# HGRN2 core: intra-chunk attention moved from 64-token pieces to 128-token blocks, with the matching mask, attention tiles and output accumulation

A Trainium2 kernel in Tile, reviewed for correctness before it was run.

## The reference

~~~python
import math
import jax, jax.numpy as jnp
from jax import lax
import numpy as np
D_MODEL = 1024
BATCH = 1
SEQ = 1024
DEPTH = 2
N_EVEN = (DEPTH + 1) // 2
N_ODD = DEPTH // 2
D_FF = 4 * D_MODEL
NORM_EPS = 1e-5
SSD_WIDTH = D_MODEL
SSD_HEAD_DIM = 64
SSD_HEADS = SSD_WIDTH // SSD_HEAD_DIM
SSD_GROUPS = 2
SSD_STATE = 128
SSD_CONV = 4
SSD_CHUNK = 128
SSD_XBC = SSD_WIDTH + 2 * SSD_GROUPS * SSD_STATE
SSD_IN = SSD_WIDTH + SSD_XBC + SSD_HEADS
GMLP_WIDTH = D_MODEL
GMLP_GROUPS = 8
GMLP_GROUP_DIM = GMLP_WIDTH // GMLP_GROUPS
GMLP_CHUNK = 128
EVEN_IN = SSD_IN + 2 * GMLP_WIDTH
EVEN_MIX = SSD_WIDTH + GMLP_WIDTH
CONF_WIDTH = D_MODEL
CONF_KERNEL = 31
HGRN_HEADS = 8
HGRN_EXPAND = 128
HGRN_HEAD_V = D_MODEL // HGRN_HEADS
HGRN_K = HGRN_HEADS * HGRN_EXPAND
HGRN_V = HGRN_HEADS * HGRN_HEAD_V
HGRN_CHUNK = 64
ODD_IN = 2 * CONF_WIDTH + 2 * HGRN_K + 2 * HGRN_V
ODD_MIX = CONF_WIDTH + HGRN_V
kernel_name = "hybrid_ssd_gmlp_conformer_hgrn2_trunk"
def rmsnorm(x, g):
    xf = x.astype(jnp.float32)
    y = xf * lax.rsqrt(jnp.mean(xf * xf, axis=-1, keepdims=True) + NORM_EPS)
    return (y * g).astype(x.dtype)
def layernorm(x, g, b):
    xf = x.astype(jnp.float32)
    mu = jnp.mean(xf, axis=-1, keepdims=True)
    var = jnp.mean(jnp.square(xf - mu), axis=-1, keepdims=True)
    return ((xf - mu) * lax.rsqrt(var + NORM_EPS) * g + b).astype(x.dtype)
def causal_depthwise_conv(x, w, b):
    width = w.shape[0]
    xp = jnp.pad(x, ((0, 0), (width - 1, 0), (0, 0)))
    y = lax.conv_general_dilated(xp, w[:, None, :].astype(x.dtype), window_strides=(1,), padding="VALID",
                                 dimension_numbers=("NWC", "WIO", "NWC"), feature_group_count=x.shape[-1])
    return y + b
def ssd_mixer(proj, conv_w, conv_b, dt_bias, a_log, d_skip, norm_g):
    bsz, seqlen, _ = proj.shape
    nc, q = seqlen // SSD_CHUNK, SSD_CHUNK
    g, hpg, p, n = SSD_GROUPS, SSD_HEADS // SSD_GROUPS, SSD_HEAD_DIM, SSD_STATE
    z, xbc, dt = jnp.split(proj, [SSD_WIDTH, SSD_WIDTH + SSD_XBC], axis=-1)
    xbc = jax.nn.silu(causal_depthwise_conv(xbc, conv_w, conv_b))
    xs, bm, cm = jnp.split(xbc, [SSD_WIDTH, SSD_WIDTH + g * n], axis=-1)
    xs = xs.astype(jnp.float32).reshape(bsz, nc, q, g, hpg, p)
    bm = bm.astype(jnp.float32).reshape(bsz, nc, q, g, n)
    cm = cm.astype(jnp.float32).reshape(bsz, nc, q, g, n)
    dt = jax.nn.softplus(dt.astype(jnp.float32).reshape(bsz, nc, q, g, hpg) + dt_bias.reshape(g, hpg))
    a = -jnp.exp(a_log.astype(jnp.float32)).reshape(g, hpg)
    acs = jnp.cumsum(dt * a, axis=2)
    xdt = xs * dt[..., None]
    causal = jnp.tril(jnp.ones((q, q), dtype=bool))
    seg = acs[:, :, :, None] - acs[:, :, None, :]
    lmat = jnp.exp(jnp.where(causal[:, :, None, None], seg, -jnp.inf))
    cb = jnp.einsum("bclgn,bcsgn->bclsg", cm, bm)
    y_diag = jnp.einsum("bclsgj,bcsgjp->bclgjp", cb[..., None] * lmat, xdt)
    decay_to_end = jnp.exp(acs[:, :, -1:] - acs)
    decay_from_start = jnp.exp(acs)
    chunk_decay = jnp.exp(acs[:, :, -1])
    def step(h, inp):
        b_c, c_c, x_c, dte, dfs, cd = inp
        y_off = jnp.einsum("blgn,bgjpn,blgj->blgjp", c_c, h, dfs)
        h = h * cd[..., None, None] + jnp.einsum("blgn,blgj,blgjp->bgjpn", b_c, dte, x_c)
        return h, y_off
    h0 = jnp.zeros((bsz, g, hpg, p, n), jnp.float32)
    sw = lambda t: jnp.moveaxis(t, 1, 0)
    _, y_off = lax.scan(step, h0, (sw(bm), sw(cm), sw(xdt), sw(decay_to_end), sw(decay_from_start), sw(chunk_decay)))
    y = y_diag + jnp.moveaxis(y_off, 0, 1) + d_skip.astype(jnp.float32).reshape(g, hpg)[:, :, None] * xs
    y = y.reshape(bsz, seqlen, SSD_WIDTH) * jax.nn.silu(z.astype(jnp.float32))
    yg = y.reshape(bsz, seqlen, g, SSD_WIDTH // g)
    yg = yg * lax.rsqrt(jnp.mean(yg * yg, axis=-1, keepdims=True) + NORM_EPS)
    return (yg.reshape(bsz, seqlen, SSD_WIDTH) * norm_g).astype(proj.dtype)
def gmlp_mixer(proj, ln_g, ln_b, w_s, b_s):
    bsz, seqlen, _ = proj.shape
    nc, q = seqlen // GMLP_CHUNK, GMLP_CHUNK
    u, v = jnp.split(jax.nn.gelu(proj, approximate=False), 2, axis=-1)
    v = layernorm(v, ln_g, ln_b).reshape(bsz, nc, q, GMLP_GROUPS, GMLP_GROUP_DIM)
    causal = jnp.tril(jnp.ones((q, q), dtype=bool))
    w = jnp.where(causal[None], w_s, 0.0)
    mixed = jnp.einsum("gts,bcsgd->bctgd", w, v) + jnp.transpose(b_s)[:, :, None]
    return (u * mixed.reshape(bsz, seqlen, GMLP_WIDTH)).astype(proj.dtype)
def conformer_conv_mixer(proj, conv_w, conv_b, ln_g, ln_b):
    a, gate = jnp.split(proj, 2, axis=-1)
    h = a * jax.nn.sigmoid(gate)
    h = causal_depthwise_conv(h, conv_w, conv_b)
    return jax.nn.silu(layernorm(h, ln_g, ln_b)).astype(proj.dtype)
def hgrn2_mixer(proj, lower_bound, norm_g):
    bsz, seqlen, _ = proj.shape
    nc, c, h, dk, dv = seqlen // HGRN_CHUNK, HGRN_CHUNK, HGRN_HEADS, HGRN_EXPAND, HGRN_HEAD_V
    qx, fx, ix, gx = jnp.split(proj, [HGRN_K, 2 * HGRN_K, 2 * HGRN_K + HGRN_V], axis=-1)
    fx = fx.astype(jnp.float32).reshape(bsz, nc, c, h, dk)
    lb = lower_bound.reshape(h, dk)
    log_f = jnp.logaddexp(jnp.log(lb), jnp.log1p(-lb) + jax.nn.log_sigmoid(fx))
    k = (1.0 - lb) * jax.nn.sigmoid(-fx)
    qv = qx.astype(jnp.float32).reshape(bsz, nc, c, h, dk) * (dk ** -0.5)
    iv = ix.astype(jnp.float32).reshape(bsz, nc, c, h, dv)
    bcum = jnp.cumsum(log_f, axis=2)
    mid = bcum[:, :, c // 2:c // 2 + 1]
    qg = qv * jnp.exp(bcum - mid)
    kg = k * jnp.exp(mid - bcum)
    causal = jnp.tril(jnp.ones((c, c), dtype=bool))
    att = jnp.where(causal, jnp.einsum("bnthk,bnshk->bnhts", qg, kg), 0.0)
    o_intra = jnp.einsum("bnhts,bnshv->bnthv", att, iv)
    q_dec = qv * jnp.exp(bcum)
    k_dec = k * jnp.exp(bcum[:, :, -1:] - bcum)
    chunk_decay = jnp.exp(bcum[:, :, -1])
    def step(s, inp):
        qd, kd, vc, cd = inp
        o = jnp.einsum("blhk,bhkv->blhv", qd, s)
        s = s * cd[..., None] + jnp.einsum("blhk,blhv->bhkv", kd, vc)
        return s, o
    s0 = jnp.zeros((bsz, h, dk, dv), jnp.float32)
    sw = lambda t: jnp.moveaxis(t, 1, 0)
    _, o_inter = lax.scan(step, s0, (sw(q_dec), sw(k_dec), sw(iv), sw(chunk_decay)))
    o = (o_intra + jnp.moveaxis(o_inter, 0, 1)).reshape(bsz, seqlen, h, dv)
    o = o * lax.rsqrt(jnp.mean(o * o, axis=-1, keepdims=True) + NORM_EPS) * norm_g.reshape(h, dv)
    o = o.reshape(bsz, seqlen, HGRN_V) * jax.nn.silu(gx.astype(jnp.float32))
    return o.astype(proj.dtype)
def setup_inputs(seed: int = 0) -> dict:
    key = jax.random.key(seed)
    ks = iter(jax.random.split(key, 32))
    nrm = lambda shape, scale: jax.random.normal(next(ks), shape, jnp.float32) * scale
    gain = lambda shape: 1.0 + nrm(shape, 0.02)
    dt0 = jnp.exp(jax.random.uniform(next(ks), (N_EVEN, SSD_HEADS), jnp.float32, math.log(1e-3), math.log(1e-1)))
    return {
        "x": nrm((BATCH, SEQ, D_MODEL), 1.0),
        "even_w_in": nrm((N_EVEN, D_MODEL, EVEN_IN), D_MODEL ** -0.5),
        "even_w_out": nrm((N_EVEN, EVEN_MIX, D_MODEL), EVEN_MIX ** -0.5),
        "ssd_conv_w": nrm((N_EVEN, SSD_CONV, SSD_XBC), SSD_CONV ** -0.5),
        "ssd_conv_b": nrm((N_EVEN, SSD_XBC), 0.02),
        "ssd_dt_bias": dt0 + jnp.log(-jnp.expm1(-dt0)),
        "ssd_a_log": jnp.log(jax.random.uniform(next(ks), (N_EVEN, SSD_HEADS), jnp.float32, 1.0, 16.0)),
        "ssd_d": gain((N_EVEN, SSD_HEADS)),
        "ssd_norm_g": gain((N_EVEN, SSD_WIDTH)),
        "gmlp_ln_g": gain((N_EVEN, GMLP_WIDTH)),
        "gmlp_ln_b": nrm((N_EVEN, GMLP_WIDTH), 0.02),
        "gmlp_w_s": nrm((N_EVEN, GMLP_GROUPS, GMLP_CHUNK, GMLP_CHUNK), GMLP_CHUNK ** -0.5),
        "gmlp_b_s": gain((N_EVEN, GMLP_GROUPS, GMLP_CHUNK)),
        "odd_w_in": nrm((N_ODD, D_MODEL, ODD_IN), D_MODEL ** -0.5),
        "odd_w_out": nrm((N_ODD, ODD_MIX, D_MODEL), ODD_MIX ** -0.5),
        "conf_conv_w": nrm((N_ODD, CONF_KERNEL, CONF_WIDTH), CONF_KERNEL ** -0.5),
        "conf_conv_b": nrm((N_ODD, CONF_WIDTH), 0.02),
        "conf_ln_g": gain((N_ODD, CONF_WIDTH)),
        "conf_ln_b": nrm((N_ODD, CONF_WIDTH), 0.02),
        "hgrn_lb_logits": nrm((N_ODD, HGRN_K), 0.1),
        "hgrn_norm_g": gain((N_ODD, HGRN_V)),
        "mix_norm_g": gain((DEPTH, D_MODEL)),
        "ffn_norm_g": gain((DEPTH, D_MODEL)),
        "ffn_w1": nrm((DEPTH, D_MODEL, D_FF), D_MODEL ** -0.5),
        "ffn_w2": nrm((DEPTH, D_FF, D_MODEL), D_FF ** -0.5),
        "final_norm_g": gain((D_MODEL,)),
    }
def reference(x, even_w_in, even_w_out, ssd_conv_w, ssd_conv_b, ssd_dt_bias, ssd_a_log, ssd_d, ssd_norm_g,
              gmlp_ln_g, gmlp_ln_b, gmlp_w_s, gmlp_b_s, odd_w_in, odd_w_out, conf_conv_w, conf_conv_b,
              conf_ln_g, conf_ln_b, hgrn_lb_logits, hgrn_norm_g, mix_norm_g, ffn_norm_g, ffn_w1, ffn_w2,
              final_norm_g):
    lb_all = jnp.cumsum(jax.nn.softmax(hgrn_lb_logits.astype(jnp.float32), axis=0), axis=0)
    lb_all = lb_all - lb_all[:1]
    for layer in range(DEPTH):
        h = rmsnorm(x, mix_norm_g[layer])
        if layer % 2 == 0:
            e = layer // 2
            proj = h @ even_w_in[e]
            ssd_y = ssd_mixer(proj[..., :SSD_IN], ssd_conv_w[e], ssd_conv_b[e], ssd_dt_bias[e],
                              ssd_a_log[e], ssd_d[e], ssd_norm_g[e])
            gmlp_y = gmlp_mixer(proj[..., SSD_IN:], gmlp_ln_g[e], gmlp_ln_b[e], gmlp_w_s[e], gmlp_b_s[e])
            y = jnp.concatenate([ssd_y, gmlp_y], axis=-1) @ even_w_out[e]
        else:
            o = layer // 2
            proj = h @ odd_w_in[o]
            conf_y = conformer_conv_mixer(proj[..., :2 * CONF_WIDTH], conf_conv_w[o], conf_conv_b[o],
                                          conf_ln_g[o], conf_ln_b[o])
            hgrn_y = hgrn2_mixer(proj[..., 2 * CONF_WIDTH:], lb_all[o], hgrn_norm_g[o])
            y = jnp.concatenate([conf_y, hgrn_y], axis=-1) @ odd_w_out[o]
        x = x + y
        h = rmsnorm(x, ffn_norm_g[layer])
        x = x + jnp.square(jax.nn.relu(h @ ffn_w1[layer])) @ ffn_w2[layer]
    return rmsnorm(x, final_norm_g)
_first_inputs = setup_inputs
def setup_inputs(seed=0):
    import zlib
    import numpy as np
    out = dict(_first_inputs(seed))
    spreads = {}
    factors = {'ssd_conv_b': 3.106,
     'ssd_d': 6.889,
     'ssd_norm_g': 4.572,
     'gmlp_ln_g': 8.0,
     'gmlp_ln_b': 8.0,
     'gmlp_b_s': 6.787,
     'conf_conv_b': 6.217,
     'conf_ln_g': 8.0,
     'conf_ln_b': 8.0,
     'hgrn_norm_g': 8.0,
     'final_norm_g': 2.798}
    for name, (base, spread) in spreads.items():
        noise = np.random.default_rng([zlib.crc32(name.encode()), seed]).standard_normal(out[name].shape)
        drawn = base * np.exp(spread * noise) if base else spread * noise
        out[name] = __import__('jax').numpy.asarray(drawn.astype(out[name].dtype))
    for name, factor in factors.items():
        out[name] = (out[name] * factor).astype(out[name].dtype)
    return out
_narrow_inputs = setup_inputs
def setup_inputs(seed=0):
    out = dict(_narrow_inputs(seed))
    wider = {'ssd_d': 4.39,
     'ssd_norm_g': 3.85,
     'gmlp_ln_g': 4.77,
     'gmlp_ln_b': 5.1,
     'gmlp_b_s': 3.87,
     'conf_ln_g': 6.04,
     'conf_ln_b': 6.07,
     'hgrn_norm_g': 7.33,
     'ffn_norm_g': 7.71,
     'final_norm_g': 3.16}
    for name, times in wider.items():
        mean = out[name].mean()
        out[name] = (mean + times * (out[name] - mean)).astype(out[name].dtype)
    return out
_drawn_inputs = setup_inputs
def setup_inputs(seed=0):
    import zlib
    import numpy as np
    out = dict(_drawn_inputs(seed))
    spreads = {}
    factors = {}
    for name, (base, spread) in spreads.items():
        noise = np.random.default_rng([zlib.crc32(name.encode()), seed]).standard_normal(out[name].shape)
        drawn = base * np.exp(spread * noise) if base else spread * noise
        out[name] = __import__('jax').numpy.asarray(drawn.astype(out[name].dtype))
    for name, factor in factors.items():
        out[name] = (out[name] * factor).astype(out[name].dtype)
    return out
~~~

## The kernel before

This version passed the check below.

Parts that the change does not touch are left out, as marked.

~~~python
from collections import deque
import concourse.bass as bass
import concourse.tile as tile
from concourse import mybir
F32 = mybir.dt.float32
F32R = mybir.dt.float32r
BF16 = mybir.dt.bfloat16
U32 = mybir.dt.uint32
AF = mybir.ActivationFunctionType
ALU = mybir.AluOpType
PSUM = bass.MemoryType.PSUM
DRAM = bass.MemoryType.DRAM
P = 128
D = 1024
T = 1024
HALF = 512
NT = 8
EPS = 1e-5
FF = 4096
WB = 1040
VEC = [
    ("mixg0", 8), ("mixg1", 8), ("ffng0", 8), ("ffng1", 8), ("fing", 8),
# ... lines 23 to 25 left out
VOFF, NV = {}, 0
# ... lines 27 to 29 left out
def hs(half):
    return slice(half * HALF, (half + 1) * HALF)
HP = 500
SEGW = (slice(0, 512), slice(512, 768), slice(768, 1024))
SEGS = tuple(slice(i, i + 256) for i in range(0, 1024, 256))
def R(ap):
    return ap.bitcast(F32R)
def bcast_mid(ap, n):
    return ap.unsqueeze(1).broadcast_to([ap.shape[0], n, ap.shape[1]])
def bcast_last(ap, n):
    return ap.unsqueeze(2).broadcast_to([ap.shape[0], ap.shape[1], n])
class Trunk:
# ... lines 42 to 53 left out
    def slot(self, name="s"):
        return self.sp.tile([P, 1024], F32, tag="s", name=self.nm(name))
    def mm_ps(self):
        return self.psA.tile([P, HALF], F32, tag="mm", name=self.nm("mm"))
    def sm_ps(self):
        return self.psB.tile([P, HALF], F32, tag="sm", name=self.nm("sm"))
    def small(self, shape, tag, bufs=2, dt=F32):
        if shape == [P, 256]:
            return self.kp.tile(shape, F32, tag="h2", bufs=self.nh2, name=self.nm(tag))
        if shape == [P, HALF] or shape[1:] == [4, P]:
            sq = tag == "sq"
            t = self.kp.tile([P, HALF], F32, tag=tag if sq else "hs", bufs=self.nsq if sq else self.nhs, name=self.nm(tag))
            return t if len(shape) == 2 else t.rearrange("p (a b) -> p a b", b=P)
        if shape == [P, P]:
            return self.kp.tile(shape, F32, tag="qs", bufs=14, name=self.nm(tag))
        return self.kp.tile(shape, dt, tag=tag, bufs=bufs, name=self.nm(tag))
# ... lines 70 to 75 left out
    def wop(self, name):
        return self.wp.tile([P, WB], F32, tag="wo", bufs=2 * self.nwh, name=self.nm(name))
    def wraw(self, src):
        t = self.wp.tile([P, WB], F32, tag="wr", bufs=self.nwr, name=self.nm("wr"))
# ... lines 80 to 105 left out
    def drain_low(self):
        while self.lows:
            self.lows.popleft()()
    def dense(self, ps, w, acts, r, w0=0, ws=P, first=True, last=True):
        wh, wl = w
        n = len(acts)
        for k, (ah, al) in enumerate(acts):
            c = slice(w0 + k * ws, w0 + k * ws + P)
            mm = self.nc.tensor.matmul
            mm(ps, R(wh[:, c]), R(ah[:, r]), start=(first and k == 0), stop=False)
            mm(ps, R(wh[:, c]), R(al[:, r]), start=False, stop=False)
            mm(ps, R(wl[:, c]), R(ah[:, r]), start=False, stop=(last and k == n - 1))
    def dense_tok(self, ps, ws, acts, t, n):
        r = slice(t * P, (t + 1) * P)
        mm = self.nc.tensor.matmul
        for k, (ah, al) in enumerate(acts):
            wh, wl = ws[k // 4]
            c = slice((k % 4) * n, (k % 4) * n + n)
            mm(ps[:, :n], R(ah[:, r]), R(wh[:, c]), start=(k == 0), stop=False)
            mm(ps[:, :n], R(ah[:, r]), R(wl[:, c]), start=False, stop=False)
            mm(ps[:, :n], R(al[:, r]), R(wh[:, c]), start=False, stop=(k == len(acts) - 1))
    def lnexp(self, after):
        with self.tc.issue_after(after.ins):
            self.nc.scalar.preload_act_table_set("natural_log_exp_and_others")
    def rstd(self, src, out, scale, shape):
        nc = self.nc
        vv = self.small(shape, "rs_v%d" % shape[1])
        tt = self.small(shape, "rs_t%d" % shape[1])
        nc.vector.tensor_scalar(vv, src, scale, EPS, ALU.mult, ALU.add)
        nc.scalar.activation(tt, vv, AF.Ln)
        nc.scalar.activation(out, tt, AF.Exp, scale=-0.5)
        nc.scalar.activation(tt, out, AF.Square)
        nc.vector.tensor_tensor(tt, tt, vv, ALU.mult)
        nc.vector.tensor_scalar(tt, tt, -0.5, 1.5, ALU.mult, ALU.add)
        nc.vector.tensor_tensor(out, out, tt, ALU.mult)
    def psum_parts(self, acc, r):
        n = r.stop - r.start
        ps = self.sm_ps()[:, :n]
        self.nc.tensor.matmul(ps, self.ones, acc[:, r], start=True, stop=True)
        return ps
    def norm_start(self, X, g, split=True):
        lo = [self.slot("hl") for _ in range(NT)]
        hi = [self.slot("hh") for _ in range(NT)] if split else None
# ... lines 149 to 175 left out
    def scaled_split(self, x, g, h, lo):
        self.nc.scalar.activation(R(h), x, AF.Copy, scale=g)
        self.nc.vector.scalar_tensor_tensor(R(lo), x, g, h, ALU.mult, ALU.subtract)
    def norm_rows(self, st, square=False):
        for half in range(2):
            r = hs(half)
# ... lines 182 to 188 left out
    def wino_ops(self, st, r, k):
# ... lines 190 to 199 left out
        if r.stop <= HALF:
            op("B11", y, r)
            op("B21", z, r)
            return
        q = slice(r.start - HALF, r.stop - HALF)
        b11, b21 = X[k][:, q], X[k + 4][:, q]
        t2 = self.small([P, n], "bt")
# ... lines 207 to 250 left out
    def ffn_in(self, l, st, hid, load):
        nc, ops, tt = self.nc, st["ops"], self.nc.vector.tensor_tensor
        w1, nhead = self.a["w1"][l], self.nhead
        L, H = slice(0, HALF), slice(HALF, 2 * HALF)
        def prod(ps, w, name, first, last):
            for k in range(4):
                b = ops[name, k]
                c = slice(k * P, k * P + P)
                cl = slice(HALF + k * P, HALF + k * P + P)
                mm = nc.tensor.matmul
                mm(ps, R(w[:, c]), R(b[:, L]), start=(first and k == 0), stop=False, skip_group_check=not first)
                mm(ps, R(w[:, c]), R(b[:, H]), start=False, stop=False, skip_group_check=not first)
                mm(ps, R(w[:, cl]), R(b[:, L]), start=False, stop=(last and k == 3), skip_group_check=not first)
        def weights():
            def op(src):
# ... lines 266 to 269 left out
            def comb(x, y, f):
# ... lines 271 to 273 left out
                return t
            raws = lambda u, n: [self.wraw(w1[2 * u + i]) for i in range(n)]
            for u in range(nhead):
                ra, = raws(u, 1)
# ... lines 278 to 307 left out
        def unit(u, ws):
            pa, pb = self.mm_ps(), self.sm_ps()
            prod(pa, ws(), "B11", True, True)
            prod(pb, ws(), "B21", True, True)
            h0 = self.slot("hid")
            s1 = snap(pa)
            tt(h0[:, L], s1, pb, ALU.add)
            square(h0[:, L])
            yield
            prod(pa, ws(), "T2", False, True)
            s2 = snap(pa)
            pc = self.mm_ps()
            prod(pc, ws(), "T1", True, True)
            s5 = snap(pc)
            prod(pa, ws(), "T3", False, True)
            s3 = snap(pa)
            h1 = self.slot("hid")
            tt(h1[:, H], s3, s5, ALU.add)
            square(h1[:, H])
            prod(pc, ws(), "B22", False, True)
            tt(h0[:, H], s2, pc, ALU.add)
            square(h0[:, H])
            nc.scalar.dma_start(hid[2 * u], h0)
            prod(pa, ws(), "T4", False, True)
            square(h1[:, L], pa)
            nc.scalar.dma_start(hid[2 * u + 1], h1)
        units = [unit(u, nextw) for u in range(FF // P // 2)]
        late = lambda *names: [f(name) for name in names for f in st["late"]]
        for u in range(nhead):
            if u == nhead - 2:
# ... lines 338 to 340 left out
        for u, g in enumerate(units):
# ... lines 342 to 345 left out
            if u == nhead:
                self.lnexp(self.last_relu)
                self.norm_rows(st, True)
        return first
    def ffn(self, l, st, xd, norm_g):
        nc = self.nc
        hid = self.dp.tile([FF // P, P, T], F32, name=self.nm("hid"))
        w2 = self.a["w2"][l]
        X = [self.slot("x") for _ in range(NT)]
# ... lines 355 to 374 left out
    def dt_prep(self, after):
        nc = self.nc
        n = NT * 16
        f = lambda nme: self.small([P, P], nme)
        dt, t1, t2, t3, t4 = f("dt"), f("dt1"), f("dt2"), f("dt3"), f("dt4")
        al = self.kp.tile([P, 32], F32, tag="al", bufs=1, name="al")
        nc.sync.dma_start(al, self.a["dta"])
        v3 = lambda t: t.rearrange("p (c h) -> p c h", h=16)
        nc.vector.tensor_tensor(v3(dt), v3(self.dtraw), bcast_mid(al[:, :16], NT), ALU.add)
        nc.vector.tensor_scalar(t1, dt, 0.0, None, ALU.max)
        nc.vector.tensor_scalar(t2, dt, 0.0, None, ALU.min)
# ... lines 386 to 397 left out
        ea = self.kp.tile([P, 16], F32, tag="ea", bufs=1, name="ea")
        with self.tc.issue_after(after.ins):
            nc.scalar.activation(ea, al[:, 16:], AF.Exp)
        nc.vector.tensor_scalar(ea, ea, -1.0, None, ALU.mult)
        nc.vector.tensor_tensor(v3(t1), v3(dt), bcast_mid(ea, NT), ALU.mult)
        ps = self.sm_ps()
        nc.tensor.matmul(ps[:, :n], self.tri, t1, start=True, stop=True)
        pt = self.sm_ps()
        nc.tensor.matmul(pt[:, :n], self.ones, t1, start=True, stop=True)
        acs, cd, dd = f("acs"), f("cd"), f("dd")
        nc.vector.tensor_copy(acs, ps[:, :n])
# ... lines 409 to 411 left out
        nc.vector.tensor_tensor(dd, dd, dt, ALU.mult)
        pa = self.sm_ps()
        nc.tensor.transpose(pa[:, :P], acs, self.ident)
        at, et = f("at"), f("et")
        nc.vector.tensor_copy(at, pa[:, :P])
        nc.scalar.activation(et, pa[:, :P], AF.Exp)
        self.acs_d = self.dp.tile([P, P], F32, name="acs_d")
        self.dfs_d = self.dp.tile([P, P], F32, name="dfs_d")
        nc.sync.dma_start(self.acs_d, at)
        nc.sync.dma_start(self.dfs_d, et)
        self.dt, self.acs, self.cd, self.dtdte = dt, acs, cd, dd
    def load_x(self, X, seg, tiles=range(NT)):
        r = slice(seg * 256, seg * 256 + 256)
        for i in tiles:
            self.nc.sync.dma_start(X[i][:, r], self.a["xT"][i][:, r])
    def gmlp(self, st):
        nc, a = self.nc, self.a
        acts = self.acts(st)
        V = [self.slot("v") for _ in range(NT)]
        self.dtraw = self.small([P, P], "dtraw")
        mv = self.kp.tile([P, 16], F32, tag="mv", bufs=1, name="mv")
        rc = self.kp.tile([P, 8], F32, tag="rc", bufs=1, name="rc")
        rv = self.kp.tile([P, 8], F32, tag="rv", bufs=1, name="rv")
# ... lines 435 to 467 left out
        def factors():
            ps = self.sm_ps()
            for t in range(NT):
                nc.tensor.matmul(ps[:, t:t + 1], st["acc"][:, t * P:t * P + P], self.ones[:, 0:1], start=True, stop=True)
            self.rstd(ps[:, :NT], rc, 1.0 / D, [P, NT])
        seg = lambda j: slice(256 * j, 256 * j + 256)
        wq = [[], []]
        for kh in range(2):
# ... lines 476 to 503 left out
        def mix(g, ug):
            sh = [P, P]
            wsr, wst, bst = self.small(sh, "wsr", 2), self.small(sh, "wst", 2), self.small(sh, "bs", 2)
            gs = slice(g * P, (g + 1) * P)
            nc.sync.dma_start(wsr, a["wst"][:, gs])
            nc.sync.dma_start(bst, a["bs"][:, gs])
            nc.vector.memset(wst, 0.0)
            nc.vector.copy_predicated(wst, self.tri_u, wsr)
            for half in range(2):
                r = hs(half)
                ps = self.sm_ps()
                for c in range(4):
                    nc.tensor.matmul(ps[:, c * P:(c + 1) * P], V[half * 4 + c][:, gs], wst, start=True, stop=True)
                t = self.small([P, HALF], "sq")
                nc.vector.tensor_tensor(t.rearrange("p (c t) -> p c t", t=P), ps.rearrange("p (c t) -> p c t", t=P),
                                        bcast_mid(bst, 4), ALU.add)
                nc.vector.tensor_tensor(ug[:, r], t, ug[:, r], ALU.mult)
            nc.sync.dma_start(self.gmd[g], ug)
# ... lines 522 to 536 left out
    def conv4(self, b, st, dst):
        nc = self.nc
        cw = lambda k: self.v("cw", k * 12 + b)
        nc.vector.tensor_scalar(dst, st, cw(3), self.v("cb", b), ALU.mult, ALU.add)
        for k in range(3):
# ... lines 542 to 556 left out
    def ssd_chunks(self, g, Y, B, C):
        nc = self.nc
        Y4 = Y[4 * g:4 * g + 4]
        b8 = lambda t: t.rearrange("p (h e) -> p h e", e=64)
        box = {}
        def prep(c):
            r = slice(c * P, (c + 1) * P)
            hc = slice(c * 16 + g * 8, c * 16 + g * 8 + 8)
            A = self.slot("A")
            A3 = A.rearrange("p (h l) -> p h l", l=P)
# ... lines 567 to 574 left out
            nc.scalar.activation(A, A, AF.Exp)
            px = self.sm_ps()
            for i in range(4):
                nc.tensor.transpose(px[:, i * P:(i + 1) * P], Y4[i][:, r], self.ident)
            xd, xe = self.small([P, HALF], "xd", 2), self.small([P, HALF], "xe", 2)
            nc.vector.tensor_tensor(b8(xd), b8(px), bcast_last(self.dt[:, hc], 64), ALU.mult)
            nc.vector.tensor_tensor(b8(xe), b8(px), bcast_last(self.dtdte[:, hc], 64), ALU.mult)
            pc = self.sm_ps()
            nc.tensor.transpose(pc[:, :P], B[:, r], self.ident)
            nc.tensor.matmul(pc[:, P:2 * P], B[:, r], C[:, r], start=True, stop=True)
            bt, cb = self.small([P, P], "bt", 2), self.small([P, P], "cbm", 2)
            nc.scalar.copy(bt, pc[:, :P])
            nc.vector.tensor_tensor(cb, pc[:, P:2 * P], self.tri, ALU.mult)
            nc.vector.tensor_tensor(A3, A3, bcast_mid(cb, 8), ALU.mult)
            box[c] = (A3, df, xd, xe, bt)
        def state(c):
            r = slice(c * P, (c + 1) * P)
            hc = slice(c * 16 + g * 8, c * 16 + g * 8 + 8)
            A3, df, xd, xe, bt = box[c]
            hT = box.get("hT")
            yd = None
            if c > 0:
                yd = self.small([P, HALF], "yd", 2)
                po = self.sm_ps()
                for i in range(4):
                    nc.tensor.matmul(po[:, i * P:(i + 1) * P], hT[:, i * P:(i + 1) * P], C[:, r], start=True, stop=True)
                nc.vector.tensor_tensor(yd.rearrange("p (i l) -> p i l", l=P), po.rearrange("p (i l) -> p i l", l=P),
                                        df, ALU.mult)
            if c < NT - 1:
                pst = self.sm_ps()
                nc.tensor.matmul(pst, bt, xe, start=True, stop=True)
                hn = self.small([P, HALF], "hT", 2)
                if c == 0:
# ... lines 608 to 613 left out
        def diag(c):
            r = slice(c * P, (c + 1) * P)
            A3, df, xd, xe, bt, yd = box.pop(c)
            py = self.sm_ps()
            for i in range(4):
                for j in range(2):
                    h = 2 * i + j
                    nc.tensor.matmul(py[64 * j:64 * j + 64, i * P:(i + 1) * P], xd[:, h * 64:(h + 1) * 64], A3[:, h, :],
                                     start=True, stop=True)
            if c > 0:
                nc.vector.tensor_tensor(yd, yd, py, ALU.add)
# ... lines 625 to 638 left out
    def ssd(self, st, norm_g):
        nc, a = self.nc, self.a
        acts = self.acts(st)
        Y = [None] * NT
        hi, lo = [None] * NT, [None] * NT
        def xgroup(g, fill):
            B, C = self.xbc(8 + g, acts, fill), self.xbc(10 + g, acts, fill)
# ... lines 646 to 692 left out
        BC = xgroup(0, 0)
# ... lines 694 to 696 left out
        BC = xgroup(1, 1)
# ... lines 698 to 705 left out
        X = [self.slot("x") for _ in range(NT)]
# ... lines 707 to 727 left out
    def lower_bound(self):
# ... lines 729 to 731 left out
        f = lambda n: self.kp.tile([P, 8], F32, tag=n, bufs=1, name=n)
# ... lines 733 to 770 left out
    def conv31(self, i, st):
# ... lines 772 to 784 left out
                self.cacc = self.slot("cacc")
                nc.vector.tensor_copy(self.cacc, box["d"])
            else:
                nc.vector.tensor_tensor(self.cacc, self.cacc, box["d"], ALU.add)
        for k in range(31):
            self.lows.append(lambda k=k: tap(k))
        self.lows.append(done)
    def hgrn_proj(self, h, acts):
        nc, a = self.nc, self.a
        hd = {}
        tt, ts, act = nc.vector.tensor_tensor, nc.vector.tensor_scalar, nc.scalar.activation
        c64 = lambda t: t.rearrange("p (n c) -> p n c", c=64)
        wf = self.wload(a["wf"][h])
        A, B, k = self.slot("hA"), self.slot("hB"), self.slot("hk")
        for half in range(2):
            r = hs(half)
            ps = self.mm_ps()
            self.dense(ps, wf, acts, r)
            act(B[:, r], ps, AF.Abs)
            act(A[:, r], ps, AF.Relu, scale=-1.0)
            sg = act(k[:, r], ps, AF.Sigmoid, scale=-1.0)
            yield hd
        self.lnexp(sg)
        act(B, B, AF.Exp, scale=-1.0)
        act(B, B, AF.Ln, bias=1.0)
        tt(A, A, B, ALU.add)
        act(B, A, AF.Abs, bias=self.lb_d[:, h:h + 1])
        act(B, B, AF.Exp, scale=-1.0)
        act(B, B, AF.Ln, bias=1.0)
        ts(A, A, self.lb_nk[:, h:h + 1], self.lb_nlog[:, h:h + 1], ALU.add, ALU.min)
        tt(B, A, B, ALU.subtract)
        mid, cf = self.small([P, 16], "hmid", 2), self.small([P, 16], "hcf", 2)
        nc.vector.tensor_reduce(mid, c64(B)[:, :, 0:33], mybir.AxisListType.X, ALU.add)
        tt(c64(B)[:, :, 0], c64(B)[:, :, 0], mid, ALU.subtract)
        N = self.slot("hN")
        nc.vector.tensor_tensor_scan(N, self.rmask, B, 0.0, ALU.mult, ALU.add)
        tt(cf[:, 1:16], c64(N)[:, 0:15, 63], mid[:, 1:16], ALU.add)
        act(cf[:, 1:16], cf[:, 1:16], AF.Exp, scale=-1.0)
        wq = self.wload(a["wq"][h])
        q = self.slot("q")
        for half in range(2):
            ps = self.mm_ps()
            self.dense(ps, wq, acts, hs(half))
            hd["qlast"] = act(q[:, hs(half)], ps, AF.Copy, scale=float(P) ** -0.5)
            yield hd
        qg, kg = self.slot("qg"), self.slot("kg")
        act(kg, N, AF.Exp, bias=self.lb_k[:, h:h + 1])
        act(qg, N, AF.Exp, scale=-1.0)
        tt(kg, kg, k, ALU.mult)
        tt(qg, qg, q, ALU.mult)
        hd.update(qg=qg, kg=kg, cf=cf)
        wi = [self.wload(a["wig"][h, kh]) for kh in range(2)]
        iv, sg = self.slot("iv"), self.slot("sg")
        iv3, sg3 = iv.rearrange("p (c v) -> p c v", v=P), sg.rearrange("p (c v) -> p c v", v=P)
        for t in range(0, NT, 2):
            ps = self.mm_ps()
            self.dense_tok(ps[:, 0:256], wi, acts, t, 256)
            self.dense_tok(ps[:, 256:512], wi, acts, t + 1, 256)
            p4 = ps.rearrange("p (c k v) -> p c k v", k=2, v=P)
            nc.scalar.copy(iv3[:, t:t + 2, :], p4[:, :, 0, :])
            hd["last"] = nc.scalar.activation(sg3[:, t:t + 2, :], p4[:, :, 1, :], AF.Silu)
            yield hd
        hd.update(iv=iv, sg=sg)
        yield hd
    def hgrn_core(self, h, hd):
        nc = self.nc
        qg, kg, iv, cf = hd["qg"], hd["kg"], hd["iv"], hd["cf"]
        kt = [self.small([P, HALF], "kt") for _ in range(2)]
        b = lambda n: slice(n * P, (n + 1) * P)
        for half in range(2):
            ps = self.sm_ps()
            for c in range(4):
                nc.tensor.transpose(ps[:, b(c)], kg[:, b(half * 4 + c)], self.ident)
            nc.scalar.copy(kt[half], ps)
        yield
        at = self.att[h % 2]
        at3 = at.rearrange("p (c t) -> p c t", t=64)
        ps = self.sm_ps()
        ps3 = ps.rearrange("p (c t) -> p c t", t=64)
        for n in range(16):
            j, p = n % 2, n // 2
            m0 = n * 64
            nc.tensor.matmul(ps[64 * j:64 * j + 64, p * 64 + 32:p * 64 + 64], kg[:, m0:m0 + 64],
                             qg[:, m0 + 32:m0 + 64], start=True, stop=True)
            nc.tensor.matmul(ps[64 * j:64 * j + 32, p * 64:p * 64 + 32], kg[:, m0:m0 + 32],
                             qg[:, m0:m0 + 32], start=True, stop=True)
        nc.vector.copy_predicated(at3[:, :, 32:64], bcast_mid(self.blk_u[:, 32:64], NT), ps3[:, :, 32:64])
        for j in range(2):
            pr = slice(64 * j, 64 * j + 32)
            nc.vector.copy_predicated(at3[pr, :, 0:32], bcast_mid(self.blk_u[pr, 0:32], NT), ps3[pr, :, 0:32])
        yield
        V = [self.slot("V"), self.slot("V")]
        vv = lambda n: V[n // 8][:, b(n % 8)]
        nc.gpsimd.memset(vv(0), 0.0)
        Z = None
        for q8 in range(2):
            ps = [self.sm_ps(), self.sm_ps()]
            for n in range(q8 * 8, min(q8 * 8 + 8, 15)):
                pr = slice((n % 2) * 64, (n % 2) * 64 + 64)
                nc.tensor.matmul(ps[n % 2][:, b((n // 2) % 4)], kt[n // 8][pr, b((n // 2) % 4)], iv[pr, b(n // 2)],
                                 start=True, stop=True)
            for n in range(q8 * 8, min(q8 * 8 + 8, 15)):
                src = ps[n % 2][:, b((n // 2) % 4)]
                zn = self.small([P, P], "Z")
                if n == 0:
                    nc.vector.tensor_copy(zn, src)
                else:
                    nc.vector.scalar_tensor_tensor(zn, Z, cf[:, n:n + 1], src, ALU.mult, ALU.add)
                nc.scalar.activation(vv(n + 1), zn, AF.Copy, scale=cf[:, n + 1:n + 2])
                Z = zn
            yield
        yield
        yield
        o = self.slot("o")
        ss, rs = self.small([P, 8], "hss", 2), self.small([P, 8], "hrs", 2)
        o3 = o.rearrange("p (c v) -> p c v", v=P)
        for half in range(2):
            r = hs(half)
            ps = self.sm_ps()
            for c in range(4):
                p = half * 4 + c
                for j in range(2):
                    pr = slice(64 * j, 64 * j + 64)
                    nc.tensor.matmul(ps[pr, b(c)], at[pr, p * 64:p * 64 + 64], iv[pr, b(p)], start=True, stop=False)
                for j in range(2):
                    n = 2 * p + j
                    nc.tensor.matmul(ps[64 * j:64 * j + 64, b(c)], qg[:, n * 64:(n + 1) * 64], vv(n),
                                     start=False, stop=True)
            s2 = self.small([P, HALF], "s2")
            sq = nc.scalar.activation(s2, ps, AF.Square)
            nc.vector.tensor_tensor(o[:, r], ps, hd["sg"][:, r], ALU.mult)
            nc.vector.tensor_reduce(ss[:, half * 4:half * 4 + 4], s2.rearrange("p (c v) -> p c v", v=P),
                                    mybir.AxisListType.X, ALU.add)
            yield
        self.lnexp(sq)
        self.rstd(ss, rs, 1.0 / P, [P, 8])
        nc.vector.tensor_tensor(o3, o3, bcast_last(rs, P), ALU.mult)
        nc.sync.dma_start(self.hgd[h], o)
        yield
    def hgrn_load(self, h, gate):
        nc = self.nc
        b = lambda n: slice(n * P, (n + 1) * P)
        o, yh, yl = self.slot("ol"), self.slot("hyh"), self.slot("hyl")
        with self.tc.issue_after(gate.ins):
            nc.sync.dma_start(o, self.hgd[h])
        for half in range(2):
            r = hs(half)
            ps = self.sm_ps()
            for c in range(4):
                nc.tensor.transpose(ps[:, b(c)], o[:, b(half * 4 + c)], self.ident)
            with self.tc.high_priority(HP):
                self.scaled_split(ps, self.v("hng", h), yh[:, r], yl[:, r])
        return yh, yl
    def conf_centre(self, CY):
        nc = self.nc
        tt = nc.vector.tensor_tensor
        acc = self.cacc
        for half in range(2):
            r = hs(half)
            ps = self.psum_parts(acc, r)
            mu = self.small([P, HALF], "mu", 2)
            nc.scalar.activation(mu, ps, AF.Copy, scale=1.0 / D)
            for i in range(NT):
                tt(CY[i][:, r], CY[i][:, r], mu, ALU.subtract)
                if i == 0:
                    nc.scalar.activation(acc[:, r], CY[i][:, r], AF.Square)
                else:
                    t = self.small([P, HALF], "sq")
                    self.csq = nc.scalar.activation(t, CY[i][:, r], AF.Square)
                    tt(acc[:, r], acc[:, r], t, ALU.add)
                if i % 4 == 3:
                    yield
    def conf_out(self, CY, CH):
        nc = self.nc
        tt = nc.vector.tensor_tensor
        acc = self.cacc
        rs = [None, None]
        self.lnexp(self.csq)
        for half in range(2):
            ps = self.psum_parts(acc, hs(half))
            rs[half] = self.small([P, HALF], "rs", 2)
            self.rstd(ps, rs[half], 1.0 / D, [P, HALF])
        yield
        for i in range(NT):
            ch, cl = self.slot("ch"), self.slot("cl")
            for half in range(2):
                r = hs(half)
                tt(CY[i][:, r], CY[i][:, r], rs[half], ALU.mult)
                nc.scalar.activation(CY[i][:, r], CY[i][:, r], AF.Silu, scale=self.v("clg", i), bias=self.v("clb", i))
                self.split(CY[i][:, r], ch[:, r], cl[:, r])
            CH[i] = (ch, cl)
            yield
    def odd(self, st, norm_g):
        nc, a = self.nc, self.a
        acts = self.acts(st)
        self.lower_bound()
        self.att = []
        for i in range(2):
            t = self.small([P, HALF], "att")
            nc.gpsimd.memset(t, 0.0)
            self.att.append(t)
        self.hgd = self.dp.tile([NT, P, T], F32, name="hgd")
        prs = [self.conf_pair(i) for i in range(2)]
# ... lines 988 to 992 left out
        for h in range(NT):
            for hd in self.hgrn_proj(h, acts):
                self.unit(1, self.nlow)
            if h + 2 < NT:
                pr = self.conf_pair(h + 2)
                for half in range(2):
                    self.conf_half(h + 2, pr, half, acts, 1, self.nlow)
                self.conv31(h + 2, pr[2])
            self.steps.append(self.hgrn_core(h, hd))
        X = [self.slot("x") for _ in range(NT)]
        gate = hd["last"]
        norm = norm_g(X)
        CH = [None] * NT
        CY = []
        HG = []
# ... lines 1008 to 1028 left out
        HG = HG2
# ... lines 1030 to 1036 left out
        self.out_chunk([a["woc"][0]], [CH[:4]], X, fill=1)
        self.drain()
        self.out_chunk([a["woc"][1]], [CH[4:]], X, norm=norm, segs=SEGW)
        return X, norm
    def dump(self, X):
        for i in range(NT):
            self.nc.sync.dma_start(self.out[i], X[i])
    def build(self):
        tc, nc, a = self.tc, self.nc, self.a
        with tc.tile_pool(name="kp", bufs=1) as self.kp, tc.tile_pool(name="wp", bufs=1) as self.wp, \
                tc.tile_pool(name="sp", bufs=self.nslots) as self.sp, \
                tc.tile_pool(name="psA", bufs=4, space=PSUM) as self.psA, \
                tc.tile_pool(name="psB", bufs=4, space=PSUM) as self.psB, \
                tc.tile_pool(name="dp", bufs=1, space=DRAM) as self.dp:
            self.vec = self.kp.tile([P, NV], F32, name="vec")
            cm = self.kp.tile([P, 512], F32, name="cm")
            self.rmask = self.kp.tile([P, T], BF16, name="rmask")
            nc.gpsimd.memset(self.rmask, 1.0)
            nc.gpsimd.memset(self.rmask.rearrange("p (n c) -> p n c", c=64)[:, :, 0:1], 0.0)
            X = [self.slot("x") for _ in range(NT)]
            nc.scalar.dma_start(self.vec, a["vec"])
            nc.scalar.dma_start(cm, a["cmat"])
            self.ident, self.tri, self.ones = cm[:, 0:P], cm[:, P:2 * P], cm[:, 2 * P:3 * P]
            self.tri_u, self.blk_u = self.tri.bitcast(U32), cm[:, 3 * P:4 * P].bitcast(U32)
            self.xd = [self.dp.tile([NT, P, T], F32, name=f"xd{i}") for i in range(3)]
            self.zd = self.dp.tile([NT, P, T], F32, name="zd")
            self.cyd = self.dp.tile([NT, P, T], F32, name="cyd")
            self.gmd = self.dp.tile([NT, P, T], F32, name="gmd")
            st = self.norm_start(X, "mixg0")
            self.gmlp(st)
            X, norm = self.ssd(st, lambda X: self.wino_start(X, "ffng0", self.xd[0]))
            if self.stop == 1:
                return self.dump(X)
            X, norm = self.ffn(0, norm, self.xd[0], lambda X: self.norm_start(X, "mixg1"))
            if self.stop == 2:
                return self.dump(X)
            for o in range(NT):
                nc.sync.dma_start(self.xd[1][o], X[o])
            X, norm = self.odd(norm, lambda X: self.wino_start(X, "ffng1", self.xd[2]))
            if self.stop == 3:
                return self.dump(X)
            X, norm = self.ffn(1, norm, self.xd[2], lambda X: self.norm_start(X, "fing", False))
            self.norm_fin(norm, SEGS[-1])
def layout(inputs):
    import numpy as np
    f = lambda n: np.asarray(inputs[n])
    def blocks(w):
        return np.ascontiguousarray(w.reshape(8, P, -1, P).transpose(2, 1, 0, 3)).reshape(-1, P, 1024)
    def kout(w, kt, cols):
        n = w.shape[0] // (kt * P)
        return np.ascontiguousarray(w.reshape(n, kt, P, 1024 // cols, cols).transpose(0, 3, 2, 1, 4)).reshape(
            n, 1024 // cols, P, kt * cols)
    def tok(ws):
        w = np.concatenate(ws, axis=1)
        n = w.shape[1]
        return np.ascontiguousarray(w.reshape(2, 4, P, n).transpose(0, 2, 1, 3)).reshape(2, P, 4 * n)
    cols = lambda v: np.ascontiguousarray(v.reshape(-1, P).T)
    ei, eo, oi, oo = f("even_w_in")[0], f("even_w_out")[0], f("odd_w_in")[0], f("odd_w_out")[0]
    z, xbc, dt, u, vv = ei[:, :1024], ei[:, 1024:2560], ei[:, 2560:2576], ei[:, 2576:3600], ei[:, 3600:]
    rows = lambda v: np.ascontiguousarray(np.broadcast_to(v, (P, v.shape[-1])))
    r = {}
    r["xT"] = np.ascontiguousarray(f("x")[0].T).reshape(NT, P, T)
    parts = {
        "mixg0": cols(f("mix_norm_g")[0]), "mixg1": cols(f("mix_norm_g")[1]),
        "ffng0": cols(f("ffn_norm_g")[0]), "ffng1": cols(f("ffn_norm_g")[1]), "fing": cols(f("final_norm_g")),
        "cw": cols(f("ssd_conv_w")[0]), "cb": cols(f("ssd_conv_b")[0]),
        "dsk": cols(np.repeat(f("ssd_d")[0], 64)), "ssdg": cols(f("ssd_norm_g")[0]),
        "kw": cols(f("conf_conv_w")[0]), "kb": cols(f("conf_conv_b")[0]),
        "clg": cols(f("conf_ln_g")[0]), "clb": cols(f("conf_ln_b")[0]), "lbl": cols(f("hgrn_lb_logits")[0]),
        "hng": cols(f("hgrn_norm_g")[0]),
    }
    r["vec"] = np.ascontiguousarray(np.concatenate([parts[n] for n, _ in VEC], axis=1))
    eye = np.eye(P, dtype=np.float32)
    tri = np.triu(np.ones((P, P), np.float32))
    blk = np.zeros((P, P), np.float32)
    blk[:64, :64] = blk[64:, :64] = tri[:64, :64]
    r["cmat"] = np.concatenate([eye, tri, np.ones((P, P), np.float32), blk], axis=1)
    r["wv"] = np.stack([tok([vv[:, 256 * q:256 * q + 256], dt[:, 4 * q:4 * q + 4]]) for q in range(4)])
    r["wu"] = blocks(u)
    r["wxbc"] = blocks(xbc)
    r["wz"] = blocks(z)
    r["wog"] = kout(eo[1024:], 4, 256)
    r["wos"] = kout(eo[:1024], 4, 256)
    r["lng"], r["lnb"] = rows(f("gmlp_ln_g")[0]), rows(f("gmlp_ln_b")[0])
    r["wst"] = np.ascontiguousarray(f("gmlp_w_s")[0].transpose(2, 0, 1)).reshape(P, 1024)
    r["bs"] = rows(f("gmlp_b_s")[0].reshape(-1))
    r["dta"] = rows(np.concatenate([f("ssd_dt_bias")[0], f("ssd_a_log")[0]]))
    r["wca"], r["wcg"] = blocks(oi[:, :1024]), blocks(oi[:, 1024:2048])
    r["wq"], r["wf"] = blocks(oi[:, 2048:3072]), blocks(oi[:, 3072:4096])
    wi, wg = oi[:, 4096:5120], oi[:, 5120:]
    r["wig"] = np.stack([tok([wi[:, P * h:P * h + P], wg[:, P * h:P * h + P]]) for h in range(8)])
    r["woc"], r["woh"] = kout(oo[:1024], 4, 256), kout(oo[1024:], 4, 256)
    r["w1"] = np.stack([blocks(f("ffn_w1")[l]) for l in range(2)])
    r["w2"] = np.stack([kout(f("ffn_w2")[l], 4, 256) for l in range(2)])
    return r
def kernel(**inputs):
    import numpy as _np
    import concourse.bacc as _bacc
    import concourse.tile as _tile
    from concourse import mybir as _mybir
    from concourse.bass_utils import run_bass_kernel_spmd as _run
    nc = _bacc.Bacc("TRN2", target_bir_lowering=False, num_devices=1, dynamic_dma_scratch_size=1024)
    arrays, aps = {}, {}
    for name, a in layout(inputs).items():
        arrays[f"in_{name}_dram"] = a
        aps[name] = nc.dram_tensor(f"in_{name}_dram", a.shape, _mybir.dt.from_np(a.dtype), kind="ExternalInput").ap()
    out = nc.dram_tensor("out_0_dram", (NT, P, T), F32, kind="ExternalOutput").ap()
    with _tile.TileContext(nc) as tc:
        Trunk(tc, aps, out).build()
    r = _run(nc, [arrays], core_ids=[0])
    y = r.results[0]["out_0_dram"]
    return _np.ascontiguousarray(y.reshape(1024, T).T).reshape(1, T, D)
~~~

## The change

The change computes HGRN2 intra-chunk attention for two 64-token chunks at a time. One 128x128 matmul per token tile replaces four narrow ones, and a block-diagonal causal mask selects the valid entries through a predicated copy into two pre-zeroed tiles. The output stage then needs one full-height matmul per token tile for the intra part. The per-chunk inter part accumulates on top in the same PSUM bank, which cuts the TensorE instruction count.

~~~diff
--- before.py
+++ after.py
@@ -856,24 +856,17 @@
             for c in range(4):
                 nc.tensor.transpose(ps[:, b(c)], kg[:, b(half * 4 + c)], self.ident)
             nc.scalar.copy(kt[half], ps)
         yield
-        at = self.att[h % 2]
-        at3 = at.rearrange("p (c t) -> p c t", t=64)
-        ps = self.sm_ps()
-        ps3 = ps.rearrange("p (c t) -> p c t", t=64)
-        for n in range(16):
-            j, p = n % 2, n // 2
-            m0 = n * 64
-            nc.tensor.matmul(ps[64 * j:64 * j + 64, p * 64 + 32:p * 64 + 64], kg[:, m0:m0 + 64],
-                             qg[:, m0 + 32:m0 + 64], start=True, stop=True)
-            nc.tensor.matmul(ps[64 * j:64 * j + 32, p * 64:p * 64 + 32], kg[:, m0:m0 + 32],
-                             qg[:, m0:m0 + 32], start=True, stop=True)
-        nc.vector.copy_predicated(at3[:, :, 32:64], bcast_mid(self.blk_u[:, 32:64], NT), ps3[:, :, 32:64])
-        for j in range(2):
-            pr = slice(64 * j, 64 * j + 32)
-            nc.vector.copy_predicated(at3[pr, :, 0:32], bcast_mid(self.blk_u[pr, 0:32], NT), ps3[pr, :, 0:32])
-        yield
+        at = self.att
+        for half in range(2):
+            ps = self.sm_ps()
+            for c in range(4):
+                m = b(half * 4 + c)
+                nc.tensor.matmul(ps[:, b(c)], kg[:, m], qg[:, m], start=True, stop=True)
+            v4 = lambda t: t.rearrange("p (c t) -> p c t", t=P)
+            nc.vector.copy_predicated(v4(at[half]), bcast_mid(self.blk_u, 4), v4(ps))
+            yield
         V = [self.slot("V"), self.slot("V")]
         vv = lambda n: V[n // 8][:, b(n % 8)]
         nc.gpsimd.memset(vv(0), 0.0)
         Z = None
@@ -902,15 +895,13 @@
             r = hs(half)
             ps = self.sm_ps()
             for c in range(4):
                 p = half * 4 + c
-                for j in range(2):
-                    pr = slice(64 * j, 64 * j + 64)
-                    nc.tensor.matmul(ps[pr, b(c)], at[pr, p * 64:p * 64 + 64], iv[pr, b(p)], start=True, stop=False)
-                for j in range(2):
-                    n = 2 * p + j
-                    nc.tensor.matmul(ps[64 * j:64 * j + 64, b(c)], qg[:, n * 64:(n + 1) * 64], vv(n),
-                                     start=False, stop=True)
+                nc.tensor.matmul(ps[:, b(c)], at[half][:, b(c)], iv[:, b(p)], start=(c == 0), stop=False, skip_group_check=True)
+            for n in range(half * 8, half * 8 + 8):
+                pr = slice(64 * (n % 2), 64 * (n % 2) + 64)
+                nc.tensor.matmul(ps[pr, b((n // 2) % 4)], qg[:, n * 64:(n + 1) * 64], vv(n), start=False, stop=True,
+                                 skip_group_check=True)
             s2 = self.small([P, HALF], "s2")
             sq = nc.scalar.activation(s2, ps, AF.Square)
             nc.vector.tensor_tensor(o[:, r], ps, hd["sg"][:, r], ALU.mult)
             nc.vector.tensor_reduce(ss[:, half * 4:half * 4 + 4], s2.rearrange("p (c v) -> p c v", v=P),
@@ -1108,9 +1099,9 @@
     r["vec"] = np.ascontiguousarray(np.concatenate([parts[n] for n, _ in VEC], axis=1))
     eye = np.eye(P, dtype=np.float32)
     tri = np.triu(np.ones((P, P), np.float32))
     blk = np.zeros((P, P), np.float32)
-    blk[:64, :64] = blk[64:, :64] = tri[:64, :64]
+    blk[:64, :64] = blk[64:, 64:] = tri[:64, :64]
     r["cmat"] = np.concatenate([eye, tri, np.ones((P, P), np.float32), blk], axis=1)
     r["wv"] = np.stack([tok([vv[:, 256 * q:256 * q + 256], dt[:, 4 * q:4 * q + 4]]) for q in range(4)])
     r["wu"] = blocks(u)
     r["wxbc"] = blocks(xbc)
~~~

## The check

The check is the build for the chip, then a run in the instruction-level simulator with its race detector on. The run must end, and the outputs must be finite and agree with the reference within bounds. The ways it can end:

A. it passes
B. a data race: two accesses to the same memory (SBUF, PSUM or DRAM) that nothing orders, a PSUM bank conflict among them
C. a semaphore race: a wait that different increments can meet, or an increment or clear that is not ordered with a wait and can change what the wait sees
D. deadlock or hang: instructions wait on each other for ever, whether the build finds the cycle, the simulator stops, or the run times out
E. NaN or inf turns up in an output or on the way
F. wrong values: finite, but they differ from the reference by more than the check allows
G. a read of memory that was never written or still holds another tile's data, or an access out of bounds
H. the build refuses the kernel: no space, an operand or instruction that the hardware rules do not allow, or a check of the builder such as low-precision accumulation
I. the chip stops the program with an error

## The review, before the run

**Layout and mask (safe).** `matmul(ps[:, b(c)], kg[:, m], qg[:, m])` gives rows s and columns t of one 128-token tile. `blk[:64, :64] = blk[64:, 64:]` keeps s <= t inside each 64-chunk. `v4(at[half])`, `bcast_mid(self.blk_u, 4)` and `v4(ps)` are all [128, 4, 128]. As `lhsT`, `at[half][:, b(c)]` contracts s against `iv[:, b(p)]`, whose partitions are the same 128 tokens. The unselected entries keep the zeros of the `gpsimd.memset` in `odd`, because the mask is the same for every head.

**Attention tiles (safe).** Both tiles are now used by every head instead of alternating with `h % 2`. Head h+1's predicated copies must wait for head h's output matmuls. Those matmuls come earlier in program order, so the tracked write-after-read dependency covers it. This costs overlap only.

**Output bank (safe).** Only c == 0 has `start=True`. By the Trainium skill's "PSUM — Partial Sum Buffer", that clears the written-bits of the whole 2 KiB bank on every quadrant written, here all four. Blocks c = 1..3 with `start=False` therefore overwrite. The 64-row inter matmuls find every bit set and add. A start on every c would have erased earlier bits before the second loop; the code avoids that. Same-bank accesses stay in program order, and `skip_group_check=True` covers the unusual grouping.

**Step count (small doubt).** A core now yields 10 times instead of 9, while `hgrn_proj` yields 9 times per head. For the last heads, which have no `conf_half` calls, the core lags by a step and `o` lives slightly longer. Whether this disturbs slots or `hgrn_load` depends on omitted lines. A drain before the loads would make it harmless.

**Numerics (least trust).** `qg` holds q·exp(bcum − mid) and `kg` holds k·exp(mid − bcum), centred on position 32 of each chunk. For t < 32 `qg` is large, and for s > 32 `kg` is large.

The old code never formed their product. It computed s in 0:64 with t in 32:64, and s in 0:32 with t in 0:32. It left out s in 32:64 with t in 0:32, at the price of twice as many matmuls and three copies. The new matmul forms that quadrant. It also forms the cross-chunk quadrants, which pair large `kg` with large `qg` in the same way.

With one odd layer, lb = 0, so each step contributes softplus(−fx). For fx of unit variance the mean is about 0.8. At s = 63, t = 0 the exponent sums 63 steps, about 51 for an average channel.

Channels are not average, however. `gmlp_b_s` near 6.8 times the mean of gelu (0.28) puts a component shared by all tokens into x. It is roughly 8% of the variance after layer 0, so a channel's mean fx shifts by about 0.28 standard deviation. It is slightly more in the first half of each 128-token block.

The worst of 1024 channels shifts by about 0.9. Its step mean becomes about 1.33, giving a sum near 84 with a spread of 5.5. Over 16 chunks plus the cross-chunk pairs, the maximum reaches about 92 to 95. The factors k and q/sqrt(128) subtract about 3. The fp32 limit is exp(88.7), so an inf in `ps` is more likely than not, though the margin is narrow.

`copy_predicated` does not copy the masked entries, so the final output would stay finite and correct. The inf would still be written to PSUM by the matmul and read by VectorE as an operand. A simulator that rejects non-finite values on the way stops there. The old split is hard to explain except as a guard against this.

**Other checks.** Operands start at partitions 0 or 64, each matmul stays within one bank, and the new predicated copies read only PSUM that was fully written.

Chances: A 29%, B 1%, C 1%, D 4%, E 52%, F 6%, G 3%, H 3%, I 1%.
Forecast: E

## The result

The version produced NaN or inf.

~~~text
NonfiniteError: sm1896_13155 has 4 nonfinite elements, 0.006103515625%
~~~

## The repair

A later version passed the same check. Against the failing version:

~~~diff
--- before.py
+++ after.py
@@ -857,20 +857,24 @@
                 nc.tensor.transpose(ps[:, b(c)], kg[:, b(half * 4 + c)], self.ident)
             nc.scalar.copy(kt[half], ps)
         yield
         at = self.att
         for half in range(2):
             ps = self.sm_ps()
             for c in range(4):
                 m = b(half * 4 + c)
                 nc.tensor.matmul(ps[:, b(c)], kg[:, m], qg[:, m], start=True, stop=True)
-            v4 = lambda t: t.rearrange("p (c t) -> p c t", t=P)
-            nc.vector.copy_predicated(v4(at[half]), bcast_mid(self.blk_u, 4), v4(ps))
+            v4 = lambda t: t.rearrange("p (c j t) -> p c j t", j=2, t=64)
+            m4 = bcast_mid(self.blk_u, 4).rearrange("p c (j t) -> p c j t", j=2)
+            nc.vector.copy_predicated(v4(at[half])[:, :, :, 32:64], m4[:, :, :, 32:64], v4(ps)[:, :, :, 32:64])
+            for j in range(2):
+                pr = slice(64 * j, 64 * j + 32)
+                nc.vector.copy_predicated(v4(at[half])[pr, :, j, 0:32], m4[pr, :, j, 0:32], v4(ps)[pr, :, j, 0:32])
             yield
         V = [self.slot("V"), self.slot("V")]
         vv = lambda n: V[n // 8][:, b(n % 8)]
         nc.gpsimd.memset(vv(0), 0.0)
         Z = None
         for q8 in range(2):
             ps = [self.sm_ps(), self.sm_ps()]
             for n in range(q8 * 8, min(q8 * 8 + 8, 15)):
                 pr = slice((n % 2) * 64, (n % 2) * 64 + 64)
~~~

## Why

**The fault.** Three things act together:

- `nc.tensor.matmul(ps[:, b(c)], kg[:, m], qg[:, m], start=True, stop=True)` forms all 128x128 pairs of a token tile, including pairs the mask later drops.
- `nc.vector.copy_predicated(v4(at[half]), bcast_mid(self.blk_u, 4), v4(ps))` then takes the whole of `ps` as its source.
- Some of the dropped pairs exceed the fp32 range.

**The arithmetic.** In `hgrn_proj`, `act(kg, N, AF.Exp, bias=self.lb_k[:, h:h + 1])` and `act(qg, N, AF.Exp, scale=-1.0)` give factors exp(N) and exp(-N). N is the running sum of -log f in a 64-token chunk, shifted to be zero at position 32. Hence `kg` grows for s above 32 and `qg` grows for t below 32.

For s and t in one chunk, the product carries exp of the steps from t+1 to s. With s = 63 and t = 0 that is 63 positive steps. For pairs across two chunks, N_s of one and N_t of the other add up in the same way.

With one odd layer the lower bound is 0, so each step is softplus(-fx). Its mean is about 0.8 for unit-variance fx, so 63 steps sum to about 51. A step mean near 1.4 reaches ln of the fp32 maximum, 88.7, before the smaller k and q factors are counted. Only extreme channels get there, which fits a handful of bad elements.

The causal pairs, s <= t in one chunk, do not have this growth. The version before never formed s in 32:64 against t in 0:32, nor any cross-chunk pair.

**The message.** Four elements at 0.006103515625% means 65,536 elements in all, which is 128 x 512. That is the size of a whole `sm` tile and of the source `v4(ps)`; one matmul output is 128 x 128 = 16,384. Other reads of whole `sm` tiles have the same size, so it is the repair that ties the message to this copy. Every element of the bank had been written, so these values were computed, not left from an unwritten fill.

**The repair.** It leaves the matmuls alone and changes only which parts of `ps` are read.

- The first copy takes `v4(ps)[:, :, :, 32:64]`, every s but only t in the upper half of each chunk. There `qg` carries no positive exponent, so the product grows with at most the 31 steps in `kg`.
- The loop over `j` takes `v4(ps)[pr, :, j, 0:32]` with `pr = slice(64 * j, 64 * j + 32)`. That is s in the lower half of the same chunk, where `kg` carries no positive exponent.
- What is left unread is t in a lower half against s in the upper half of its own chunk, or against any s of the other chunk. This contains every quadrant in which both factors are large.

The new `v4` and `m4` only shape these views, so every line of the repair serves it.

The skipped entries are zero in `blk`, so `at[half]` gets the same contents as before the repair. The repair stops the read; the overflow remains in the product, because the same matmul still writes those entries to PSUM. Since that version passed, writing them unread did not trip the check. Everything else in the change, including the single `start=(c == 0)` and the shared `self.att` tiles, stays in the passing version and is cleared.

**Not settled.** The message does not give the head or half. It does not say whether the values were inf or a NaN from infinities of opposite sign, or whether the pairs lay in one chunk or across two.

## On a chip

By the code the bad values sit only where `blk_u` is zero, so a predicated copy that leaves unselected elements alone would keep the zeros in `at[half]` and the output would be right; then only the checker objects. That rests on the code alone: nothing shown states how the chip's predicated copy treats a non-finite source in an unselected lane, and no chip run is shown.

## The review in hindsight

The review forecast E and named the cause. The deciding step was to compare which quadrants were formed: "The old code never formed their product", followed by the remark that the new matmul forms that quadrant and the cross-chunk ones. It also separated the final output from the check: the masked entries are not copied, yet the inf is "written to PSUM by the matmul and read by VectorE as an operand". The repair confirms that it is the read that counts.

Two limits remain. The magnitude, "the maximum reaches about 92 to 95", rests on an estimated channel shift that no run measured; four bad elements in one tile fit a thin margin but do not confirm the figure. The review also treated the cross-chunk pairs as one group. Splitting them by halves would have shown that all pairs with t in 32:64 grow with at most the 31 steps in `kg`, which is what lets the repair's first copy take every s.

## What to carry to other kernels

When several narrow matmuls are merged into one wide matmul with a mask behind it, list the pairs that are newly formed and bound their size, not only the pairs the mask keeps. With factors such as exp(N) and exp(-N) centred inside a chunk, the dropped side can hold the product of two large factors. This check objected to non-finite values in a predicated copy's source even where the mask drops them, so narrow the source view to the part known to be finite; here that passed with the wide matmul unchanged. Dividing the reported count by the reported percentage gives an element count that helps narrow down the instruction, though several reads can share that size.
